# A change to a kernel

A Trainium2 kernel in raw Bass. Each change is traced through the code before it is run; then its result is given, and at the end why.

## The inputs

From the reference program:

~~~python
D_MODEL = 1024
BATCH = 1
SEQ = 256
DEPTH = 2
CTX_LEN = 256
GRID_W = 64
N_HEADS = 16
HEAD_DIM = D_MODEL // N_HEADS
D_FF = 2816
N_MIXERS = 2
NA_KH_MAX = 8
NA_KW = 16
NA_QC = 16
NA_KBW = 2 * NA_KW
CONV_W = 3
ROPE_BASE = 10000.0
N_MOD = 9
N_NA_LAYERS = (DEPTH + N_MIXERS - 1) // N_MIXERS
N_CONV_LAYERS = DEPTH // N_MIXERS
DN_ALPHA = (2.0 * DEPTH) ** 0.25
DN_BETA = (8.0 * DEPTH) ** -0.25
LN_EPS = 1e-6
N_META = 16
CHUNK = 128
PAD = CHUNK
ROPE_THETA = 10000.0
EPS = 1e-6
LB_FLOOR = 1e-30
RET_HEADS = 4
RET_DK = 128
RET_DV = 256
HG_HEADS = 8
HG_DK = 128
HG_DV = 128
DA_HEADS = 8
DA_DH = 64
DA_DV = 2 * DA_DH
N_BRANCH = 3
BRANCH_WIDTH = 1024
Q_BLOCK = 128
MASK_VALUE = -1e30
RET_QK_W = RET_HEADS * RET_DK
RET_V_W = RET_HEADS * RET_DV
HG_K_W = HG_HEADS * HG_DK
HG_V_W = HG_HEADS * HG_DV
DA_QK_W = DA_HEADS * 2 * DA_DH
DA_V_W = DA_HEADS * DA_DV
IN_WIDTH = sum(IN_SPLITS)
F32 = jnp.float32
_drawn_inputs = setup_inputs
def setup_inputs(seed=0):
    out = dict(first_inputs(seed))
    for name, value in second_inputs(seed + 1).items():
        if name != "x":
            out[name + "_2"] = value
    return out
def setup_inputs(seed=0):
    import zlib
    import numpy as np
    out = dict(_drawn_inputs(seed))
    spreads = {}
    factors = {'na_rpb': 26.951,
     'hg_lb_2': 13.119,
     'da_subln_g_2': 4.827,
     'norm_ffn_g_2': 2.842,
     'ffn_conv_b_2': 5.51,
     'norm_final_g_2': 8.114}
    for name, (base, spread) in spreads.items():
        noise = np.random.default_rng([zlib.crc32(name.encode()), seed]).standard_normal(out[name].shape)
        drawn = base * np.exp(spread * noise) if base else spread * noise
        out[name] = jnp.asarray(drawn.astype(out[name].dtype))
    for name, factor in factors.items():
        out[name] = (out[name] * factor).astype(out[name].dtype)
    return out
~~~

## The kernel

This version passes the check below. Parts that the changes do not touch are left out, as marked.

~~~python
from contextlib import ExitStack
import math
import numpy as np
import concourse.bass as bass
from concourse import mybir
F32 = mybir.dt.float32
F32R = mybir.dt.float32r
I32 = mybir.dt.int32
ALU = mybir.AluOpType
ACT = mybir.ActivationFunctionType
AX = mybir.AxisListType
P = 128
D = 1024
KT = D // P
F = 2816
FT = F // P
SEQ = 256
CTX = 256
N_META = 16
T1 = SEQ + CTX
# ... lines 21 to 23 left out
UW = 256
NSLOT = 4
SHALLOW = ((0, 4), (4, 4))
# ... lines 27 to 32 stand in the diff
HH = 8
DH = 8
ALPHA = (2.0 * DEPTH) ** 0.25
EPS = 1e-6
IN_W = 13312
TURN = 4
CHUNKS = ((0, 128), (128, 128), (256, 16))
LEVELS = (1, 2, 4, 8, 16, 32, 64)
# ... lines 41 to 108 left out
def gemm_steps(w):
    steps = []
    def add(name, units, src, layer=0, t0=0, T=SEQ, kch=SHALLOW, unroll=False):
        steps.append(dict(name=name, units=units, src=src, layer=layer, t0=t0, T=T, kch=kch, unroll=unroll))
    def plain(ap, col0=0):
        v = ap.rearrange("(k p) n -> p k n", p=P)
        def src(u, k0, nk):
# ... lines 116 to 119 left out
    def paired(ap, first, second):
        v = ap.rearrange("(k p) n -> p k n", p=P)
        def src(u, k0, nk):
            return [(v[:, k0:k0 + nk, bass.ds(at + P * u, P)], slice(0, nk), slice(x * P, (x + 1) * P))
                    for x, at in enumerate((first, second))]
        return src
    for layer in range(DEPTH):
        for r in range(3):
# ... lines 128 to 135 stand in the diff
                add("q", 4, plain(w["na_w_qkv"][0], 0), layer)
                add("k", 4, plain(w["na_w_qkv"][0], D), layer, T=T1)
                add("v", 4, plain(w["na_w_qkv"][0], 2 * D), layer, T=T1)
                add("res", 4, plain(w["na_w_out"][0]), layer)
                steps[-1]["r"] = r
# ... lines 141 to 146 left out
    for layer in range(DEPTH):
        w_in = w["w_in_2"][layer]
        for n, kinds in enumerate(((("store", 8, 0, 0), ("gate", 4, 2048, 16)),
# ... lines 150 to 159 left out
            steps[-1]["n"] = n
        add("add", 4, plain(w["w_out_2"][layer]), layer, T=T2)
        steps[-1]["rms"] = ("ffn_g", layer)
        add("conv", FT, paired(w["w_ffn_in_2"][layer], 0, F), layer, T=T2)
# ... lines 164 to 189 stand in the diff
    ctx = ExitStack()
    with ctx:
        def sem(name):
            return ctx.enter_context(nc.semaphore(name))
        base = 16512
        arena = nc.sbuf_usable_end - 64
        class Region:
            def __init__(self, at):
                self.at = at
            def take(self, name, shape, dt=F32):
                off = (self.at + 31) // 32 * 32
                size = 4 * int(np.prod(shape[1:]))
                self.at = off + size
                assert self.at <= arena, (name, self.at, arena)
                return nc.alloc_sbuf_tensor_at(name, shape, dt, offset=off)
        R = Region(base)
        raw = R.take("raw", [P, NSLOT, 4, UW])
        high = R.take("high", [P, NSLOT, 4, UW], F32R)
        low = R.take("low", [P, NSLOT, 4, UW], F32R)
        x_at = R.at
        X = R.take("X", [P, KT, T1])
        cols = R.take("cols", [P, NCOL])
        con1 = R.take("con1", [P, NC1])
# ... lines 213 to 218 stand in the diff
        common_end = R.at
        A = Region(common_end)
        XH = A.take("XH", [P, KT, T1], F32R)
        XL = A.take("XL", [P, KT, T1], F32R)
        inner = A.at
        GH = A.take("GH", [P, FT, T1], F32R)
        GL = A.take("GL", [P, FT, T1], F32R)
        A2 = Region(inner)
# ... lines 227 to 240 stand in the diff
        NV = A4.take("NV", [P, 4, D])
        NVT = A4.take("NVT", [P, KT, T1])
        TB = A4.take("TB", [P, NH, 6, GRID_W])
        NT = Region(A4.at - 4 * NH * 6 * GRID_W - 4 * KT * T1)
        SB = NT.take("SB", [P, 4, T1])
# ... lines 246 to 251 left out
        A5.at = max(A5.at, e1_end)
        con2 = Region(arena // 32 * 32 - 4 * NC2 - 32).take("con2", [P, NC2])
        B = Region(common_end)
# ... lines 255 to 270 left out
        MJ = B.take("MJ", [P, 8, T2])
        MG = B.take("MG", [P, 8, T2])
        assert B.at <= arena - 4 * NC2 - 96
        QB = Region(oh_at).take("QB", [P, KT, T2])
        QB1 = Region(x_at).take("QB1", [P, KT, T2])
        DEC = Region(x_at).take("DEC", [P, 3 * RH, T2])
        EX = Region(sx_at).take("EX", [P, KT, T2])
# ... lines 278 to 284 left out
        TN = Region(b_inner).take("TN", [P, KT, T2])
        PS = ctx.enter_context(nc.psum_tensor("PS", [P, 8, PW], F32))
        s_tokens = sem("tokens_loaded")
        s_out = sem("output_written")
        s_skew_out = sem("bias_skew_written")
# ... lines 290 to 299 stand in the diff
        s_gb = sem("conv_hidden_ready")
        s_hh = sem("hidden_high")
        s_hl = sem("hidden_low")
        s_adarow = sem("ada_row_ready")
        s_adacols = sem("ada_columns_turned")
        s_mod = sem("ada_columns_ready")
# ... lines 306 to 328 left out
        def rolled(s):
            return s["units"] > 4 and not s["unroll"]
        def slot_of(s, p, c):
            return (len(s["kch"]) * p + c) % NSLOT
        def ahead(s, i, p):
            nch = len(s["kch"])
            for c in range(nch):
# ... lines 336 to 342 stand in the diff
                        split(Q, slot, nk)
# ... lines 344 to 349 stand in the diff
                    two(i)
# ... lines 351 to 358 stand in the diff
            return ap.rearrange("p a t -> p (a t)")
        def bc(ap, n):
            return bass.AP(ap.tensor, ap.offset, [ap.ap[0], [0, n], *ap.ap[1:]])
        def sm(name, c=0):
            names = ("ag", "ag_", "gate", "gate_", "xg", "xb", "ab", "ab_", "lbm0", "lbm1", "olb0", "olb1",
                     "sub", "lam", "t0", "t1", "t2", "t3")
            at = names.index(name + "_" * c) * KT
            return small[:, at:at + KT]
        def smcol(name, n, c=0, w=1):
# ... lines 368 to 374 stand in the diff
            for k in (2 * v, 2 * v + 1):
                last = nc.tensor.matmul(PS[:, b, 0:T], ones[:], src[:, k, 0:T], start=(k == 0), stop=(k == KT - 1))
            return last
        def ones_sum(dst, src, n):
# ... lines 379 to 606 left out
        def da_pe(pe, layer, U_end):
# ... lines 608 to 616 left out
            for t in range(DU + 7):
# ... lines 618 to 627 left out
                if 6 <= t < DU + 6:
# ... lines 629 to 634 left out
                    for c in range(n + 1):
                        k0, kw = CHUNKS[c]
# ... lines 637 to 643 left out
                if 4 <= t < DU + 4:
# ... lines 645 to 650 left out
                    for c in range(n + 1):
                        k0, kw = CHUNKS[c]
# ... lines 653 to 744 left out
        Q_, CBT, K_ = MI[:, 0:8, :], MI[:, 8:16, :], MI[:, 16:24, :]
# ... lines 746 to 897 left out
        def left_exponents(pool, layer, n):
# ... lines 899 to 904 left out
            left, _, _ = halves((EX, MJ)[n % 2][:], LEVELS[n])
            cl, _, ref = halves(CBT, LEVELS[n])
# ... lines 907 to 945 left out
        def right_exponents(dve, layer, n):
# ... lines 947 to 952 left out
            _, er, _ = halves((EX, MJ)[n % 2][:], LEVELS[n])
            _, cr, ref = halves(CBT, LEVELS[n])
            nc.vector.tensor_tensor(er, cr, ref, ALU.subtract).then_inc(s_hr, 1)
        def level_operands(dve, layer, n):
            s = LEVELS[n]
            el, er, _ = halves((EX, MJ)[n % 2][:], s)
            kl, _, _ = halves(K_, s)
            _, qr, _ = halves(Q_, s)
            bl, br, _ = halves((QB, QB1)[n % 2][:], s)
# ... lines 962 to 966 left out
        def hg_dve(dve, link, layer):
            t, d, a, p = HT * layer, HDV * layer, HAC * layer, HPO * layer
            def pick(n):
# ... lines 970 to 975 left out
                for c, (t0, wd) in enumerate(CHUNKS):
                    mask = con2[0:wd, m:m + wd].bitcast(I32)
                    if n:
# ... lines 979 to 981 left out
                        src = PS[0:wd, level_bank(n - 1) + c, 0:HH * wd // 2]
# ... lines 983 to 1034 left out
                    nc.vector.tensor_tensor(OL[:, 2 * v:2 * v + 2, :], SY[:, v % 2, :, :],
                                            OH[:, 2 * v:2 * v + 2, :].bitcast(F32),
                                            ALU.subtract).then_inc(s_tail_low, 1)
# ... lines 1038 to 1043 stand in the diff
                for f in range(KT):
                    last = nc.tensor.transpose(PS[:, 2 * (n % 2) + f // 4, (f % 4) * P:(f % 4 + 1) * P],
                                               NVT[:, f, n * P:(n + 1) * P], ident)
                last.then_inc(s_nvt, 1)
            for u in range(2 * KT):
                if u >= 2:
                    pe.wait_ge(s_nr1, u - 1)
                src = NQ if u < KT else NK
# ... lines 1052 to 1083 left out
        def na_act(act):
# ... lines 1085 to 1091 left out
            for t in range(NU + 8):
                if 5 <= t < NU + 5:
# ... lines 1094 to 1097 left out
                    nc.scalar.copy(PT[:, u % 2, :], PS[:, 2 + u % 2, :]).then_inc(s_nc, 1)
# ... lines 1099 to 1103 left out
                if t >= 7 and (t - 7) % 4 == 3:
                    hp = (t - 7) // 4
                    act.wait_ge(s_no, 4 * hp + 4)
                    nc.scalar.copy(XH[:, hp, 0:SEQ], PS[:, 6 + hp % 2, 0:SEQ]).then_inc(s_no_high, 1)
# ... lines 1108 to 1164 left out
        def rms_act_pair(act, m, v, U_end):
            k = slice(2 * v, 2 * v + 2)
            if m:
                act.wait_ge(s_free, U_end + v - 1)
            nc.scalar.activation(rms_squares(m)[:, k, :], H[:, k, :], ACT.Square).then_inc(s_rsq, 1)
        def rms_act(act, m):
# ... lines 1171 to 1174 left out
            nc.scalar.activation(RS[:, 1, 0:T2], RS[:, 0, 0:T2], ACT.Exp, scale=-0.5).then_inc(s_rrd, 1)
            if m < 4:
                for k in range(0, KT, 2):
                    act.wait_ge(s_rmod, KT * m + k + 2)
                    nc.scalar.copy(NHh[:, k:k + 2, :], TN[:, k:k + 2, :]).then_inc(s_rxh, 1)
# ... lines 1180 to 1193 left out
        def _(sp):
# ... lines 1195 to 1198 left out
            def load(dst, loaded, parts):
                for src, ks, ns in parts:
                    sp.dma_start(dst[:, ks, ns], src).then_inc(loaded, 16)
            def load_ada(dst, loaded, n, c):
# ... lines 1203 to 1245 stand in the diff
        @block.tensor
        def _(pe):
# ... lines 1248 to 1274 stand in the diff
                    pe.wait_ge(s_mod, t)
                for j in range(4):
                    last = nc.tensor.matmul(PS[:, COL_BANK, 2 * TURN * j:2 * TURN * (j + 1)],
                                            adarow[:, j * P:(j + 1) * P], con1[:, C1["fold"]:C1["fold"] + 2 * TURN],
                                            start=True, stop=True)
# ... lines 1280 to 1286 stand in the diff
                name, T, t0 = s["name"], s["T"], s["t0"]
                if name == "res" and s["layer"] == 0 and s["r"] == 1:
# ... lines 1289 to 1301 left out
                def rows_ready(u, c, k_end):
                    if not rolled(s) and u:
                        return
                    if name in ("glu", "q", "cgate"):
                        pe.wait_ge(s_xl, 2 * norms + c + 1)
                    if s.get("after_rms"):
                        pe.wait_ge(s_rxl, 2 * rmss + c - 1)
                    if len(s["kch"]) > 2:
                        pe.wait_ge(s_hl, s["hid0"] + 2 - FT + k_end)
                    if name == "add" and len(s["kch"]) == 2:
                        pe.wait_ge(s_yl, 2 * s["layer"] + c + 1)
                    if name == "res" and s["r"] == 1 and s["layer"]:
                        pe.wait_ge(s_hl, s["hid0"] + 2 * c)
                def gemm_unit(u, p, S, slot0):
                    kch = s["kch"]
                    for c, (k0, nk) in enumerate(kch):
                        pe.wait_ge(s_low, S + c + 5)
                        rows_ready(u, c, k0 + nk)
                        if c == 0:
                            pe.wait_ge(s_free, s["U0"] + u + 1)
                        slot = (slot0 + c) % NSLOT
                        for j in range(2):
                            out = bank(p, j)[:, :, 0:T].rearrange("p a n -> p (a n)")
                            for k in range(nk):
                                wh = high[:, slot, k, j * P:(j + 1) * P]
                                wl = low[:, slot, k, j * P:(j + 1) * P]
                                xh, xl = mh[:, k0 + k, t0:t0 + T], ml[:, k0 + k, t0:t0 + T]
                                nc.tensor.matmul(out, wh, xh, start=(k0 + k == 0), stop=False)
                                nc.tensor.matmul(out, wh, xl, start=False, stop=False)
# ... lines 1331 to 1354 stand in the diff
                else:
                    if s.get("norm") and norms == 0:
# ... lines 1357 to 1362 stand in the diff
                            rms_pe_pair(pe, rmss, u - 1)
                if s.get("norm"):
                    sum_pair(3).then_inc(s_sum, 1)
                    for v in range(4):
                        pe.wait_ge(s_sq, 4 * norms + v + 1)
                        last = ones_pair(VAR_BANK, TQ, T, v)
                    last.then_inc(s_var, 1)
                    norms += 1
                    if norms == 6:
# ... lines 1372 to 1377 left out
                if name == "v":
                    na_pe(pe, U_end)
                if "mixer" in s:
                    (ret_pe, hg_pe, da_pe)[s["mixer"]](pe, s["layer"], U_end)
                    pe.wait_ge(s_ot, tail_count(s["layer"], s["mixer"]))
# ... lines 1383 to 1392 stand in the diff
                    act.wait_ge(s_modd, KT * m + k + 2)
                    T = T1 if m < 2 else SEQ
                    nc.scalar.copy(XH[:, k:k + 2, 0:T], TQ[:, k:k + 2, 0:T]).then_inc(s_xh, 1)
# ... lines 1396 to 1399 left out
                                         scale=sm("xg")[:, k:k + 1]).then_inc(s_res, 1)
            rows_due = None
# ... lines 1402 to 1419 stand in the diff
                        nc.scalar.activation(SG[:, p:p + 1, 0:T], bank(p, 0)[:, :, 0:T],
                                             ACT.Sigmoid).then_inc(s_act, 1)
                        act.wait_ge(s_free, U + 3)
                        nc.scalar.copy(GH[:, bass.ds(u, 1), 0:T], SG[:, p:p + 1, 0:T]).then_inc(s_hh, 1)
                    elif name == "cgate":
                        act.wait_ge(s_chunk, done)
                        act.wait_ge(s_free, U + 1)
                        nc.scalar.copy(SG[:, p:p + 1, 0:T], bank(p, 0)[:, :, 0:T]).then_inc(s_act, 1)
                    elif name == "bgate":
                        act.wait_ge(s_free, U + 3)
                        nc.scalar.copy(GH[:, bass.ds(2 * u, 2), 0:T],
                                       SG[:, p, :].rearrange("p (a t) -> p a t", a=2)).then_inc(s_hh, 1)
                    elif name in ("gate", "mgate"):
                        act.wait_ge(s_chunk, done)
                        nc.scalar.activation(gate_room(s, 2 * u), bank(p, 0, 2)[:, :, 0:T],
                                             ACT.Sigmoid).then_inc(s_act, 1)
                    elif name == "forget":
                        act.wait_ge(s_chunk, done)
                        ps = bank(p, 0, 2)[:, :, 0:T]
                        nc.scalar.activation(MI[:, bass.ds(8 + 2 * u, 2), :], ps, ACT.Sigmoid).then_inc(s_act, 1)
                        nc.scalar.activation(MI[:, bass.ds(16 + 2 * u, 2), :], ps, ACT.Sigmoid,
                                             scale=-1.0).then_inc(s_act, 1)
                    elif name == "conv":
                        act.wait_ge(s_chunk, done)
                        for j in range(2):
                            ft = FT * j + u
                            nc.scalar.activation(CB[:, 2 * p + j:2 * p + j + 1, :], bank(p, j)[:, :, 0:T], ACT.Identity,
                                                 bias=col("conv_b", s["layer"] * 2 * FT + ft),
                                                 scale=col("conv_w", (3 * s["layer"] + 2) * 2 * FT + ft)
                                                 ).then_inc(s_act, 1)
                        act.wait_ge(s_free, U + 3)
                        nc.scalar.activation(SG2[:, p:p + 1, :], CB[:, 2 * p:2 * p + 1, :],
                                             ACT.Sigmoid).then_inc(s_act, 1)
                        act.wait_ge(s_gb, s["gb0"] + u + 1)
                        nc.scalar.copy(G2H[:, bass.ds(u, 1), :], SG2[:, 2 + p:3 + p, :]).then_inc(s_hh, 1)
                    elif name == "add":
                        rms_act_pair(act, rmss, u, s["U0"] + 4)
                if name == "cgate":
                    act.wait_ge(s_hl, s["hid0"] + 2)
                between = None
                if rows_due is not None:
                    def between(m=rows_due):
                        residual_rows(m, SEQ)
                    rows_due = None
                if name == "gate" and s["tile"] == 16:
                    def between():
                        ret_decays(act, s["layer"])
# ... lines 1467 to 1483 stand in the diff
                    m = norms
                    for q in range(4):
                        k = slice(2 * q, 2 * q + 2)
# ... lines 1487 to 1492 left out
                    nc.scalar.activation(RS[:, 1, 0:T], RS[:, 0, 0:T], ACT.Exp, scale=-0.5).then_inc(s_rdev, 1)
# ... lines 1494 to 1516 left out
                if name == "branch" and s["n"] == 2:
                    for hf in range(2):
                        k = slice(4 * hf, 4 * hf + 4)
                        act.wait_ge(s_yadd, 8 * s["layer"] + 2 * hf + 6)
                        nc.scalar.copy(NHh[:, k, :], Y[:, k, :]).then_inc(s_yh, 1)
        @block.vector
        def _(dve):
# ... lines 1524 to 1528 left out
            norms = rmss = 0
            for _ in range(4):
                dve.sem_inc(s_low, 1)
            for _ in range(2):
                dve.sem_inc(s_free, 1)
            def split_low(S, slot, nk):
                dve.wait_ge(s_high, S + 1)
                nc.vector.tensor_tensor(low[:, slot, 0:nk, :], raw[:, slot, 0:nk, :],
                                        high[:, slot, 0:nk, :].bitcast(F32), ALU.subtract).then_inc(s_low, 1)
            def vectors(m, c):
                layer, r = divmod(m, 3)
                at = 9 * KT * layer + 3 * r * KT
                return [mod[:, c, at + x * KT:at + (x + 1) * KT] for x in range(3)]
            def columns(m):
                layer, r = divmod(m, 3)
                ng = (layer * 3 + r - 1) if m else None
                for c in range(2 if m < 2 else 1):
                    shift, scale, _ = vectors(m, c)
# ... lines 1547 to 1557 left out
            def modulate(m, src, T, before=None):
# ... lines 1559 to 1573 left out
                if before:
                    x_low(0)
                    rows(1)
                else:
                    rows(1)
# ... lines 1579 to 1590 stand in the diff
                at = slice(4 * TURN * t, 4 * TURN * (t + 1))
                bias = col("ada_b", 4 * TURN * t, 4 * TURN).rearrange("p (x j) -> p x j", j=4)
                dst = [mod[:, c, at].rearrange("p (x j) -> p x j", j=4) for c in range(2)]
                for c in range(2):
                    last = nc.vector.tensor_tensor(dst[c], parts[:, c], bias, ALU.add)
                last.then_inc(s_mod, 1)
            nc.vector.memset(epsc[:], EPS)
            nc.vector.memset(ones[:], 1.0).then_inc(s_ones, 1)
            nc.vector.memset(SCW[:], 0.0).then_inc(s_sc4, 1)
            dve.wait_ge(s_silu, 1)
            dve.wait_ge(s_sc4, 1)
            cin = cols[:, COLS["c"]:COLS["c"] + 2 * KT].rearrange("p (c k) -> p c k", c=2)
# ... lines 1603 to 1614 stand in the diff
            columns(0)
            dve.wait_ge(s_tokens, 48)
            modulate(0, X, T1)
            for s in steps:
                name, T = s["name"], s["T"]
                if name == "cgate":
# ... lines 1621 to 1627 stand in the diff
                        dve.wait_ge(s_chunk, done)
                        if u == 0:
                            dve.wait_ge(s_res, KT * (norms + 1))
# ... lines 1631 to 1637 left out
                        last.then_inc(s_free, 1)
                    elif name in ("q", "k", "v"):
                        dve.wait_ge(s_chunk, done)
                        ps = bank(p, 0, 2)[:, :, 0:T]
                        tiles = bass.ds(2 * u, 2)
                        if name == "q":
                            nc.vector.tensor_scalar(NQ[:, tiles, :], ps, HD ** -0.5, None, ALU.mult).then_inc(s_free, 1)
                        else:
                            nc.vector.tensor_copy((NK if name == "k" else NVT)[:, tiles, :], ps).then_inc(s_free, 1)
                    elif name == "cgate":
                        f = bass.ds(u, 1)
                        dve.wait_ge(s_act, s["act0"] + u + 1)
                        nc.vector.tensor_tensor(UP[:, f, 1:SEQ + 1], SG[:, p:p + 1, 0:T],
                                                bank(p, 1)[:, :, 0:T], ALU.mult).then_inc(s_free, 1)
                        dve.wait_ge(s_free, U + 3)
# ... lines 1653 to 1662 left out
                    elif name == "bgate":
                        dve.wait_ge(s_chunk, done)
                        dve.wait_ge(s_hl, s["hid0"] + u + 1)
                        nc.vector.tensor_tensor(SG[:, p, :].rearrange("p (a t) -> p a t", a=2),
                                                CV[:, bass.ds(2 * u, 2), :],
                                                bank(p, 0, 2)[:, :, 0:T], ALU.mult).then_inc(s_free, 1)
                    elif name == "store":
                        dve.wait_ge(s_chunk, done)
                        dst = MJ[:, bass.ds(2 * u, 2), :] if s["tile"] == 24 else MI[:, bass.ds(s["tile"] + 2 * u, 2), :]
                        nc.vector.tensor_copy(dst, bank(p, 0, 2)[:, :, 0:T]).then_inc(s_free, 1)
                    elif name == "gate":
                        dve.wait_ge(s_act, s["act0"] + u + 1)
                        d = gate_room(s, 2 * u)
                        nc.vector.tensor_tensor(d, d, bank(p, 0, 2)[:, :, 0:T], ALU.mult).then_inc(s_free, 1)
                    elif name in ("forget", "mgate"):
                        n = 2 if name == "forget" else 1
                        dve.wait_ge(s_act, s["act0"] + n * (u + 1))
                        dve.wait_ge(s_free, U + 2)
                        dve.sem_inc(s_free, 1)
                        if name == "forget":
                            hg_gates(dve, link, s["layer"], 2 * u)
                    elif name == "branch":
                        dve.wait_ge(s_chunk, done)
# ... lines 1686 to 1688 left out
                        nc.vector.tensor_tensor(dst[:, f, :], MG[:, f, :], ps, ALU.mult).then_inc(s_free, 1)
                        if s["n"]:
                            dve.wait_ge(s_free, U + 3)
                            nc.vector.tensor_tensor(Y[:, f, :], Y[:, f, :], MG[:, f, :], ALU.add).then_inc(s_yadd, 1)
                    elif name == "add":
                        dve.wait_ge(s_chunk, done)
                        f = bass.ds(2 * u, 2)
                        nc.vector.tensor_tensor(H[:, f, :], H[:, f, :], bank(p, 0, 2)[:, :, 0:T],
                                                ALU.add).then_inc(s_free, 1)
                    elif name == "conv":
                        for j in range(2):
                            ft = FT * j + u
                            ps = bank(p, j)
                            dve.wait_ge(s_act, s["act0"] + 3 * u + j + 1)
                            for tap in (1, 0):
# ... lines 1704 to 1711 left out
                                else:
                                    ins.then_inc(s_mid if j == 0 else s_free, 1)
                        dve.wait_ge(s_act, s["act0"] + 3 * u + 3)
# ... lines 1715 to 1717 left out
                        dve.wait_ge(s_hl, s["hid0"] + u + 1)
                        nc.vector.tensor_tensor(SG2[:, 2 + p:3 + p, :], SG2[:, p:p + 1, :],
                                                CB[:, 2 * p + 1:2 * p + 2, :], ALU.mult).then_inc(s_gb, 1)
                def glu_hidden(u, p):
                    sg = SG[:, p:p + 1, 0:T]
                    dve.wait_ge(s_act, s["act0"] + u + 1)
                    nc.vector.tensor_tensor(sg, sg, bank(p, 0)[:, :, 0:T], ALU.mult).then_inc(s_mid, 1)
                    dve.wait_ge(s_mid, s["mid0"] + u + 1)
                    nc.vector.tensor_tensor(sg, sg, bank(p, 1)[:, :, 0:T], ALU.mult).then_inc(s_free, 1)
                between = None
                if name == "gate" and s["tile"] == 32:
# ... lines 1729 to 1751 stand in the diff
                    m = norms
                    dve.wait_ge(s_sum, m + 1)
                    for q in range(4):
                        k = slice(2 * q, 2 * q + 2)
# ... lines 1756 to 1761 stand in the diff
                    link(nc.vector.tensor_scalar(sm("xg"), col("ln_g", m * KT, KT), al, None, ALU.mult))
                    link(nc.vector.tensor_scalar(sm("xb"), col("ln_b", m * KT, KT), al, None, ALU.mult))
# ... lines 1764 to 1791 left out
        def _(pool):
            pool.sem_inc(s_hl, 1)
            pool.sem_inc(s_hl, 1)
# ... lines 1795 to 1804 left out
            def hidden_low(s, u, p):
                name, T = s["name"], s["T"]
                pool.wait_ge(s_hh, s["hid0"] + u + 1)
# ... lines 1808 to 1817 left out
                nc.gpsimd.tensor_tensor(out, x, h.bitcast(F32), ALU.subtract).then_inc(s_hl, 1)
            for s in steps:
                U_end = s["U0"] + s["units"]
# ... lines 1821 to 1828 left out
                if s["name"] == "res" and s["layer"] == 0 and s["r"] == 0:
# ... lines 1830 to 1832 left out
                    for j in range(6):
                        pool.wait_ge(s_free, U_end + 3 + j)
                        for rp in range(2):
                            src = bass.AP(rpb_skew.tensor, (1 - rp + j) * RPB_W + GRID_W - 1,
# ... lines 1837 to 1884 left out
~~~

## The check

Each version is built for the chip and then run in the instruction-level simulator with its race detector on. The run must end, and the outputs must be finite and agree with the reference within bounds. A version can fail by a data race, a semaphore race, a deadlock, NaN or inf, wrong values, a read of memory that it has not written, or a refusal by the build. The simulator fills memory that was never written with NaN and refuses most reads of bytes that still belong to an earlier tile.

## Change 1, to the kernel above

~~~diff
--- before.py
+++ after.py
@@ -27,6 +27,8 @@
 DEEP = ((0, 4), (4, 4), (8, 4), (12, 4), (16, 3), (19, 3))
 ADA = DEPTH * 9 * D // PW
 ADA_FIRST = 4
+ADA_PARTS = 4 * (ADA - ADA_FIRST)
+ADA_HOSTS = ((0, 32, 80), (44, 24, 24), (68, 16, 16), (84, 4, 8))
 NH, HD = 16, 64
 GRID_W, GRID_H = 64, SEQ // 64
 RH = 4
@@ -128,8 +130,7 @@
             T = T1 if (layer, r) == (0, 0) else SEQ
             if r != 1:
                 half = 0 if r == 0 else 1
-                add("glu", FT, paired(w["ffn_w_in"][layer, half], 0, F), layer, T=T)
-                steps[-1]["with_ada"] = (layer, r) == (0, 0)
+                add("glu", FT, paired(w["ffn_w_in"][layer, half], 0, F), layer, T=T, unroll=(layer, r) == (0, 0))
                 add("res", 4, plain(w["ffn_w_out"][layer, half]), layer, T=T, kch=DEEP)
                 steps[-1]["r"] = r
             elif layer == 0:
@@ -164,26 +165,19 @@
         steps[-1]["after_rms"] = True
         add("add", 4, plain(w["w_ffn_out_2"][layer]), layer, T=T2, kch=DEEP)
         steps[-1]["rms"] = ("mix_g", layer + 1) if layer + 1 < DEPTH else ("final_g", 0)
-    U, Q, S = 0, 4 * ADA_FIRST, 0
+    U, S = 0, 0
     for s in steps:
-        s["U0"], s["Q0"], s["S0"] = U, Q, S
+        s["U0"], s["S0"] = U, S
         U += s["units"]
-        Q += s["units"] * len(s["kch"])
         S += s["units"] * len(s["kch"])
-        if s.get("with_ada"):
-            Q += 4 * (ADA - ADA_FIRST)
     return steps, S
-def ada_after(u):
-    n = ADA - ADA_FIRST
-    return range(ADA_FIRST + u * n // FT, ADA_FIRST + (u + 1) * n // FT)
-def ada_mix(s):
-    Q = s["Q0"]
-    for u in range(s["units"]):
-        yield "unit", u, Q
-        Q += 2
-        for n in ada_after(u):
-            yield "panel", n, Q
-            Q += 4
+def part_hosts():
+    return [S0 + x * n // parts for S0, n, parts in ADA_HOSTS for x in range(parts)]
+HOST = part_hosts()
+def ada_parts(S):
+    return [A for A in range(ADA_PARTS) if HOST[A] == S] if isinstance(S, int) else ()
+def turn_host(t):
+    return HOST[4 * TURN * t - 1]
 RPB_W = 128
 def two_block_kernel(nc, w, tokens, meta, cols_d, const1_d, const2_d, rpb_d, rpb_skew, out_d):
     steps, n_chunks = gemm_steps(w)
@@ -213,6 +207,7 @@
         ones = R.take("ones", [P, P])
         mod = R.take("mod", [P, 2, DEPTH * 9 * KT])
         small = R.take("small", [P, 40 * KT])
+        rs_at = (R.at + 31) // 32 * 32
         RS = R.take("RS", [P, 2, T1])
         epsc = R.take("epsc", [P, 2])
         dst = R.take("dst", [P, 4, 4])
@@ -227,14 +222,22 @@
         TC = A2.take("TC", [P, KT, T1])
         TQ = A2.take("TQ", [P, KT, T1])
         E1 = Region(A.at)
+        e1_at = (A.at + 31) // 32 * 32
         SG = E1.take("SG", [P, 2, T1])
         SC0 = 2 * (TURN - 1)
         SCW = E1.take("SCW", [P, KT, SC0 + 32])
+        adarow = E1.take("adarow", [P, T1])[:]
         e1_end = E1.at
         A3 = Region(inner)
         raw0 = A3.take("raw0", [P, 4 * ADA_FIRST, 4, UW])
         scf = A3.take("scf", [P, 4 * 2 * KT])
-        adarow = RS[:, 0, :]
+        parts_at = [Region(at).take(f"part{q}", [P, 4, UW]) for q, at in enumerate(
+            [inner + 4 * T1 * f for f in (16, 18, 20, FT + 16, FT + 18, FT + 20)]
+            + [inner + 4 * T1 * 2 * FT - 4 * 4 * UW])]
+        parts_at += [Region(e1_at).take("part_sg", [P, 4, UW]), Region(rs_at).take("part_rs", [P, 4, UW])]
+        TAIL, PSG, PRS = 6, 7, 8
+        part_slot = [A % 6 if A < 80 else (PSG, PRS)[A % 2] if A < 104 else (PSG, TAIL)[A % 2]
+                     for A in range(ADA_PARTS)]
         A4 = Region(inner)
         NQ = A4.take("NQ", [P, KT, SEQ])
         NK = A4.take("NK", [P, KT, T1])
@@ -290,10 +293,12 @@
         s_bias = sem("bias_loaded")
         s_ones = sem("ones_set")
         s_raw = [sem(f"raw_slot{q}_loaded") for q in range(NSLOT)]
+        s_part = [sem(f"ada_slot{q}_loaded") for q in range(len(parts_at))]
         s_raw0 = [sem(f"raw_first_panel{n}_loaded") for n in range(ADA_FIRST)]
         s_high = sem("high_chunks")
         s_low = sem("low_chunks")
         s_chunk = sem("chunks_multiplied")
+        s_ada = sem("ada_parts_multiplied")
         s_free = sem("units_evacuated")
         s_act = sem("act_epilogue")
         s_mid = sem("dve_epilogue_steps")
@@ -336,7 +341,7 @@
                 S = s["S0"] + 2 * nch * i + nch * p + c + 3
                 if not isinstance(S, int) or S < n_chunks:
                     yield S, slot_of(s, p, c + 3), s["kch"][c + 3][1] if c + 3 < nch else 4
-        def behind(eng, s, split, epilogue, between=None):
+        def behind(eng, s, split, epilogue, between=None, after=None):
             def two(i, first=False):
                 for p in range(2):
                     for Q, slot, nk in ahead(s, i, p):
@@ -344,6 +349,8 @@
                     if first and not p and between:
                         between()
                     epilogue(2 * i + p, p)
+                    if after:
+                        after(2 * i + p)
             two(0, True)
             if rolled(s):
                 with eng.Fori(1, s["units"] // 2) as i:
@@ -351,8 +358,20 @@
             else:
                 for i in range(1, s["units"] // 2):
                     two(i)
-        def mix_chunks(s):
-            return [Q + c for kind, _, Q in ada_mix(s) if kind == "unit" for c in range(2)]
+        def unit_of(S):
+            s = next(s for s in reversed(steps) if s["S0"] <= S)
+            return s["U0"] + (S - s["S0"]) // len(s["kch"])
+        def previous(A):
+            return next((B for B in range(A - 1, -1, -1) if part_slot[B] == part_slot[A]), None)
+        issue = []
+        for A in range(ADA_PARTS):
+            before = previous(A)
+            due = HOST[before] + 4 if before is not None else {PSG: 47, PRS: 47, TAIL: 71}.get(part_slot[A], 1)
+            issue.append(max([due] + issue[-1:]))
+        assert all(at <= HOST[A] + 4 for A, at in enumerate(issue))
+        def issued_after(S):
+            return [A for A in range(ADA_PARTS) if issue[A] == S] if isinstance(S, int) else ()
+        turn_unit = [None] + [unit_of(turn_host(t)) for t in range(1, ADA // TURN)]
         def col(name, n=0, w=1):
             return cols[:, bass.ds(COLS[name] + n, w)]
         def flat(ap):
@@ -368,7 +387,7 @@
             names = ("ag", "ag_", "gate", "gate_", "xg", "xb", "ab", "ab_", "lbm0", "lbm1", "olb0", "olb1",
                      "sub", "lam", "t0", "t1", "t2", "t3")
             return small[:, bass.ds(names.index(name + "_" * c) * KT + n, w)]
-        SUM_BANK, VAR_BANK, COL_BANK = 4, 5, 6
+        SUM_BANK, VAR_BANK, COL_BANK, ROW_BANK = 4, 5, 6, 7
         def bank(p, j, n=1):
             return PS[:, 2 * p + j:2 * p + j + n, :]
         def ones_pair(b, src, T, v):
@@ -1038,6 +1057,7 @@
         NU = 4 * KT
         def na_pe(pe, U_end):
             pe.wait_ge(s_free, U_end + 2)
+            pe.wait_ge(s_mod, ADA // TURN)
             for n in range(4):
                 if n >= 2:
                     pe.wait_ge(s_nvc, n - 1)
@@ -1203,43 +1223,37 @@
                 for x, src in enumerate(ada_src(n, c)):
                     d = dst[:, 2 * x:2 * x + 2, :].rearrange("p a n -> p (a n)")
                     sp.dma_start(d, src).then_inc(loaded, 16)
-            def slot_free(Q, s):
-                mixed = mix_chunks(steps[0])
-                if s is steps[0] and Q - NSLOT in mixed:
-                    sp.wait_ge(s_low, mixed.index(Q - NSLOT) + 5)
-                elif s is steps[0] and Q >= s["Q0"] + NSLOT:
-                    sp.wait_ge(s_chunk, Q + 1)
-                elif s is not steps[0] and isinstance(Q, int) and Q < s["Q0"] + NSLOT and s is steps[1]:
-                    sp.wait_ge(s_chunk, Q + 1)
-                elif s is not steps[0]:
-                    sp.wait_ge(s_low, Q - 4 * ADA + 1)
-            def load_unit(s, i, p):
+            def load_part(A):
+                slot, before = part_slot[A], previous(A)
+                if before is not None:
+                    sp.wait_ge(s_ada, 4 * ADA_FIRST + before + 1)
+                elif slot == PSG:
+                    sp.wait_ge(s_hl, FT + 2)
+                elif slot == TAIL:
+                    sp.wait_ge(s_chunk, steps[2]["S0"] + 4)
+                elif slot < 3:
+                    sp.wait_ge(s_ada, 4 * ADA_FIRST)
+                load_ada(parts_at[slot], s_part[slot], ADA_FIRST + A // 4, A % 4)
+            def load_unit(s, u, p, S0):
                 for c, (k0, nk) in enumerate(s["kch"]):
-                    Q, slot = s["Q0"] + len(s["kch"]) * (2 * i + p) + c, slot_of(s, p, c)
-                    slot_free(Q, s)
-                    load(raw[:, slot], s_raw[slot], s["src"](2 * i + p, k0, nk))
+                    S, slot = S0 + c, slot_of(s, p, c)
+                    if not isinstance(S, int) or S >= NSLOT:
+                        sp.wait_ge(s_low, S + 1)
+                    load(raw[:, slot], s_raw[slot], s["src"](u, k0, nk))
+                    for A in issued_after(S):
+                        load_part(A)
             for n in range(ADA_FIRST):
                 for c in range(4):
                     load_ada(raw0[:, 4 * n + c], s_raw0[n], n, c)
             for s in steps:
-                if s.get("with_ada"):
-                    for kind, n, Q in ada_mix(s):
-                        if kind == "unit":
-                            for c, (k0, nk) in enumerate(s["kch"]):
-                                slot_free(Q + c, s)
-                                load(raw[:, (Q + c) % NSLOT], s_raw[(Q + c) % NSLOT], s["src"](n, k0, nk))
-                        else:
-                            for c in range(4):
-                                slot_free(Q + c, s)
-                                load_ada(raw[:, (Q + c) % NSLOT], s_raw[(Q + c) % NSLOT], n, c)
-                elif rolled(s):
+                nch = len(s["kch"])
+                if rolled(s):
                     with sp.Fori(0, s["units"] // 2) as i:
                         for p in range(2):
-                            load_unit(s, i, p)
+                            load_unit(s, 2 * i + p, p, s["S0"] + nch * (2 * i + p))
                 else:
-                    for i in range(s["units"] // 2):
-                        for p in range(2):
-                            load_unit(s, i, p)
+                    for u in range(s["units"]):
+                        load_unit(s, u, u % 2, s["S0"] + nch * u)
             sp.wait_ge(s_modd_final, KT)
             sp.dma_start(out_d, TN[:, :, N_META:T2]).then_inc(s_out, 16)
             sp.wait_ge(s_out, 16)
@@ -1248,27 +1262,26 @@
             for _ in range(4):
                 pe.sem_inc(s_chunk, 1)
             norms = rmss = 0
-            def ada_panel(n, Q):
+            def ada_part(n, c):
                 t, x = divmod(n, TURN)
-                if x == 0 and t >= 2:
-                    pe.wait_ge(s_adarow, t - 1)
                 if n < ADA_FIRST:
-                    pe.wait_ge(s_raw0[n], 128)
-                for h in range(2):
-                    for g in range(4):
-                        k = 4 * h + g
-                        c, part = k // 2, slice(2 * (k % 2), 2 * (k % 2) + 2)
-                        if n >= ADA_FIRST and k % 2 == 0:
-                            pe.wait_ge(s_raw[(Q + c) % NSLOT], raw_count(Q + c))
-                        src = raw0[:, Q + c, part, :] if n < ADA_FIRST else raw[:, (Q + c) % NSLOT, part, :]
-                        last = nc.tensor.matmul(PS[32 * g:32 * g + 32, SUM_BANK + t % 2, :],
-                                                SCW[:, k, SC0 - 2 * x:SC0 - 2 * x + 32],
-                                                src.rearrange("p a n -> p (a n)"), start=(x == 0 and h == 0),
-                                                stop=(x == TURN - 1 and h == 1))
-                        if k % 2:
-                            last.then_inc(s_chunk, 1)
-            def raw_count(Q):
-                return 32 * ((Q - 4 * ADA_FIRST) // NSLOT + 1)
+                    src = raw0[:, 4 * n + c]
+                    if c == 0:
+                        pe.wait_ge(s_raw0[n], 128)
+                else:
+                    A = 4 * (n - ADA_FIRST) + c
+                    src = parts_at[part_slot[A]]
+                    pe.wait_ge(s_part[part_slot[A]], 32 * part_slot[:A + 1].count(part_slot[A]))
+                    if x == 0 and c == 0:
+                        pe.wait_ge(s_adarow, t)
+                for y in range(2):
+                    k = 2 * c + y
+                    h, g = divmod(k, 4)
+                    last = nc.tensor.matmul(PS[32 * g:32 * g + 32, ROW_BANK, :],
+                                            SCW[:, k, SC0 - 2 * x:SC0 - 2 * x + 32],
+                                            src[:, 2 * y:2 * y + 2, :].rearrange("p a n -> p (a n)"),
+                                            start=(x == 0 and h == 0), stop=(x == TURN - 1 and h == 1))
+                last.then_inc(s_ada, 1)
             def ada_columns(t):
                 pe.wait_ge(s_adarow, t + 1)
                 if t:
@@ -1280,7 +1293,8 @@
                 last.then_inc(s_adacols, 1)
             pe.wait_ge(s_sc4, 3)
             for n in range(ADA_FIRST):
-                ada_panel(n, 4 * n)
+                for c in range(4):
+                    ada_part(n, c)
             pe.wait_ge(s_tokens, 48)
             ada_columns(0)
             for s in steps:
@@ -1331,24 +1345,13 @@
                                 last = nc.tensor.matmul(out, wl, xh, start=False,
                                                         stop=(c == len(kch) - 1 and k == nk - 1))
                         last.then_inc(s_chunk, 1)
+                        for A in ada_parts(S + c):
+                            ada_part(ADA_FIRST + A // 4, A % 4)
                 def sum_pair(v):
                     pe.wait_ge(s_free, s["U0"] + v + 3)
                     return ones_pair(SUM_BANK, X, T, v)
                 U_end, nch = s["U0"] + s["units"], len(s["kch"])
-                if s.get("with_ada"):
-                    due = None
-                    for kind, n, Q in ada_mix(s):
-                        if kind == "unit":
-                            gemm_unit(n, n % 2, 2 * n, Q % NSLOT)
-                            if due is not None:
-                                ada_columns(due)
-                                due = None
-                        else:
-                            ada_panel(n, Q)
-                            if n % TURN == TURN - 1:
-                                due = n // TURN
-                    ada_columns(due)
-                elif rolled(s):
+                if rolled(s):
                     with pe.Fori(0, s["units"] // 2) as i:
                         for p in range(2):
                             gemm_unit(2 * i + p, p, s["S0"] + nch * (2 * i + p), slot_of(s, p, 0))
@@ -1357,6 +1360,8 @@
                         pe.wait_ge(s_ones, 1)
                     for u in range(s["units"]):
                         gemm_unit(u, u % 2, s["S0"] + nch * u, slot_of(s, u % 2, 0))
+                        if s["U0"] + u - 1 in turn_unit:
+                            ada_columns(turn_unit.index(s["U0"] + u - 1))
                         if u and s.get("norm"):
                             sum_pair(u - 1)
                         if u and s.get("rms"):
@@ -1383,10 +1388,9 @@
         @block.scalar
         def _(act):
             norms = rmss = 0
-            def split_high(S, slot, nk, mixed=None):
-                Q = S + 4 * ADA if mixed is None else mixed[S]
-                act.wait_ge(s_raw[slot], 8 * (Q - slot) - 96)
-                act.wait_ge(s_chunk, Q + 1)
+            def split_high(S, slot, nk):
+                act.wait_ge(s_raw[slot], 8 * (S - slot) + 32)
+                act.wait_ge(s_chunk, S + 1)
                 nc.scalar.copy(high[:, slot, 0:nk, :], raw[:, slot, 0:nk, :]).then_inc(s_high, 1)
             def split_x_high(m):
                 for k in range(0, KT, 2):
@@ -1402,18 +1406,14 @@
             act.wait_ge(s_tokens, 16)
             cin = cols[:, COLS["c"]:COLS["c"] + 2 * KT]
             nc.scalar.activation(scf[:, 0:2 * KT], cin, ACT.Sigmoid).then_inc(s_silu, 1)
-            mixed = mix_chunks(steps[0]) + [steps[1]["Q0"] + x for x in range(3)]
-            def split_mixed(first, end):
-                for S in range(len(mixed)):
-                    if first <= mixed[S] < end:
-                        split_high(S, mixed[S] % NSLOT, 4, mixed)
-            split_mixed(4 * ADA_FIRST, 4 * ADA_FIRST + 3)
+            for S in range(3):
+                split_high(S, S, 4)
             split_x_high(0)
             for s in steps:
                 name, T = s["name"], s["T"]
                 def epilogue(u, p):
                     U = s["U0"] + u
-                    done = s["Q0"] + len(s["kch"]) * (u + 1) + 4
+                    done = s["S0"] + len(s["kch"]) * (u + 1) + 4
                     if name == "glu":
                         act.wait_ge(s_hl, s["hid0"] + u + 1)
                         act.wait_ge(s_chunk, done)
@@ -1467,17 +1467,7 @@
                 if name == "store" and s["tile"] == 24:
                     def between():
                         hg_logs(act, s["layer"])
-                if s.get("with_ada"):
-                    for kind, n, Q in ada_mix(s):
-                        split_mixed(Q + 3, Q + (5 if kind == "unit" else 7))
-                        if kind == "unit":
-                            act.wait_ge(s_hl, s["hid0"] + n + 1)
-                            act.wait_ge(s_chunk, Q + 6)
-                            nc.scalar.activation(SG[:, n % 2, :], bank(n % 2, 0)[:, 0, :], ACT.Sigmoid).then_inc(s_act, 1)
-                            act.wait_ge(s_free, s["U0"] + n + 3)
-                            nc.scalar.copy(GH[:, n, :], SG[:, n % 2, :]).then_inc(s_hh, 1)
-                else:
-                    behind(act, s, split_high, epilogue, between)
+                behind(act, s, split_high, epilogue, between)
                 if name == "gate" and s["tile"] == 32:
                     level_exps(act, s["layer"], 0)
                 if s.get("norm"):
@@ -1579,12 +1569,15 @@
                     x_low(0)
                 x_low(1)
             def ada_rows(t):
-                dve.wait_ge(s_chunk, ada_chunk(TURN * t + TURN - 1) + 8)
+                dve.wait_ge(s_ada, 4 * TURN * (t + 1))
                 if t:
                     dve.wait_ge(s_adacols, t)
-                nc.vector.tensor_copy(adarow, PS[:, SUM_BANK + t % 2, :]).then_inc(s_adarow, 1)
-            def ada_chunk(n):
-                return 4 * n if n < ADA_FIRST else next(Q for kind, x, Q in ada_mix(steps[0]) if (kind, x) == ("panel", n))
+                nc.vector.tensor_copy(adarow, PS[:, ROW_BANK, :]).then_inc(s_adarow, 1)
+            def ada_turns(U):
+                if U in turn_unit:
+                    ada_rows(turn_unit.index(U))
+                if U - 1 in turn_unit:
+                    ada_modulation(turn_unit.index(U - 1))
             def ada_modulation(t):
                 dve.wait_ge(s_adacols, t + 1)
                 parts = PS[:, COL_BANK, 0:8 * TURN].rearrange("p (j x c) -> p c x j", j=4, c=2)
@@ -1603,12 +1596,8 @@
             sig = scf[:, 0:2 * KT].rearrange("p (c k) -> p c k", c=2)
             for c in range(2):
                 nc.vector.tensor_tensor(SCW[:, :, SC0 + c], cin[:, c, :], sig[:, c, :], ALU.mult).then_inc(s_sc4, 1)
-            mixed = mix_chunks(steps[0]) + [steps[1]["Q0"] + x for x in range(3)]
-            def split_mixed(first, end):
-                for S in range(len(mixed)):
-                    if first <= mixed[S] < end:
-                        split_low(S, mixed[S] % NSLOT, 4)
-            split_mixed(4 * ADA_FIRST, 4 * ADA_FIRST + 3)
+            for S in range(3):
+                split_low(S, S, 4)
             ada_rows(0)
             ada_modulation(0)
             dve.wait_ge(s_mod, 1)
@@ -1621,7 +1610,7 @@
                     nc.vector.memset(UP[:, :, 0:SEQ + 2:SEQ + 1], 0.0)
                 def epilogue(u, p):
                     U = s["U0"] + u
-                    done = s["Q0"] + len(s["kch"]) * (u + 1) + 4
+                    done = s["S0"] + len(s["kch"]) * (u + 1) + 4
                     if name == "glu":
                         glu_hidden(u, p)
                     elif name == "res":
@@ -1729,23 +1718,11 @@
                     def between():
                         hg_cumulate(dve, link, s["layer"])
                         right_exponents(dve, s["layer"], 0)
-                if s.get("with_ada"):
-                    due = None
-                    for kind, n, Q in ada_mix(s):
-                        split_mixed(Q + 3, Q + (5 if kind == "unit" else 7))
-                        if kind == "unit":
-                            glu_hidden(n, n % 2)
-                            if due is not None:
-                                ada_modulation(due)
-                                due = None
-                        elif n % TURN == TURN - 1:
-                            due = n // TURN
-                            ada_rows(due)
-                    ada_modulation(due)
-                    dve.wait_ge(s_mod, ADA // TURN)
+                behind(dve, s, split_low, epilogue, between,
+                       (lambda u: ada_turns(s["U0"] + u)) if s["S0"] <= HOST[-1] else None)
+                if s is steps[0]:
+                    dve.wait_ge(s_mod, 2)
                     gates(0)
-                else:
-                    behind(dve, s, split_low, epilogue, between)
                 if name == "gate" and s["tile"] == 32:
                     level_operands(dve, s["layer"], 0)
                 if s.get("norm"):
@@ -1756,6 +1733,7 @@
                         nc.vector.scalar_tensor_tensor(TC[:, k, 0:T], bc(PS[:, SUM_BANK, 0:T], 2), -1.0 / D,
                                                        X[:, k, 0:T], ALU.mult, ALU.add).then_inc(s_cen, 1)
                     if m < 5:
+                        dve.wait_ge(s_mod, (6 * (m + 1) + 5) // TURN + 1)
                         columns(m + 1)
                         gates(m + 1)
                     al = ALPHA if m < 5 else 1.0
~~~

### Trace

1. Inventory, in diff order.
 - ADA_PARTS and ADA_HOSTS are added, and the first glu step is unrolled. The Q numbering and `ada_mix` go; `ada_parts(S)` and `turn_host(t)` arrive.
 - SBUF: `adarow` moves from RS to E1. Nine part buffers alias the GH/GL tails, SG and RS.
 - Semaphores: `s_part[0..8]` and `s_ada` are new. `s_chunk` no longer counts panels.
 - `behind` gains `after`; `issue` and `turn_unit` are new.
 - PSUM: the panels move from banks 4/5 to ROW_BANK 7 alone. `na_pe` waits for `s_mod` 9.
 - SP: `load_part` and a new `load_unit`.
 - PE: `ada_part` runs after each hosted chunk, and `ada_columns` runs one unit later.
 - ACT and DVE: plain `split_high`/`split_low` counts, `ada_rows` and `ada_modulation` through `ada_turns`, and `s_mod` waits at gates and columns.

2. Chunk numbering. glu has 22 units of 2 chunks: S 0..43. The DEEP res has 4 units of 6: 44..67. q is 68..75, k 76..83, v 84..91. ADA = 18432/512 = 36, so ADA_PARTS = 128 = 80+24+16+8. HOST covers every part.

3. Does the build assert hold? First parts have issue 1. A=6 is due at HOST[0]+4 = 4 and the limit is HOST[6]+4 = 6. A=80 and 81 are due at 47, limits 48 and 49. A=105 is due at 71, limit 73. A=122 is due at 84+4 = 88, limit 89. The assert holds.

4. Raw counts. `s_raw[slot]` is waited for at 8(S-slot)+32: 32 at S=0 and 64 at S=4, two 16-increments per load. SP waits for `s_low` >= S+1 from S=4, so S=4 needs 5, i.e. chunk 0 split. But `low` is also read by PE: `split_high` waits for `s_chunk` >= S+1 and `split_low` follows `s_high`, so chunk S-4 is multiplied before either is overwritten. These counts agree.

5. Part buffers. Each is 4·256·4 = 4096 B. Slots 0..2 lie at inner+32768..45056, inside raw0 (65536 B), and `sp.wait_ge(s_ada, 4 * ADA_FIRST)` = 16 covers all raw0 reads. Slots 3..5 start at inner+2048·38 = 77824, beyond raw0 and scf. GH/GL tiles 16..21 are written from unit 16, while A<80 ends at host 31, in unit 15. Those reads precede unit 16's chunks on PE, which ACT awaits. The early aliases are ordered.

6. `adarow` in E1 follows SG and SCW: 2048 B more. NCOL and NC1 are not printed, so no total can be formed. Its writer is `tensor_copy(adarow, PS[:, ROW_BANK, :])`, before any `ada_columns` read, by `s_adarow`.

7. The initial panels. PE runs 16 parts with `s_raw0` waits of 128 (4 parts × 2 DMAs × 16), giving `s_ada` = 16. DVE `ada_rows(0)` waits for 16 and raises `s_adarow` to 1. PE `ada_columns(0)` waits for 1. `s_adacols` = 1, then modulation. This start completes.

8. Parts of turn 1 are A=0..15 (n = 4..7). At A=0, n=4, so t=1 and PE waits for `s_adarow` >= 1: met. HOST[x] = 32x//80. Chunk 0 hosts x = 0,1,2; chunk 5 hosts 13,14. For chunk 6: 15·32 = 480, 480//80 = 6; 16·32 = 512, 512//80 = 6; 17·32 = 544, 544//80 = 6. So `ada_parts(6)` = [15, 16, 17].

9. A turn boundary therefore lies inside one chunk's list. Part 16 has n = 4+4 = 8, `divmod(8, 4)` = (2, 0), c = 0. The line `if x == 0 and c == 0: pe.wait_ge(s_adarow, t)` demands `s_adarow` >= 2. Who raises it to 2, and after what?

10. `turn_unit[1]` = `unit_of(HOST[15])` = `unit_of(6)` = 0 + 6//2 = 3. On DVE, `behind` runs `epilogue(2 * i + p, p)` and only then `after(2 * i + p)`. So `ada_rows(1)`, the second increment, follows the DVE epilogue of unit 3.

11. That epilogue is `glu_hidden(3)`, which waits for `s_act` >= act0+4. ACT's unit-3 sigmoid waits for `s_chunk` >= done = 0 + 2·(3+1) + 4 = 12. `s_chunk` starts at 4 from `pe.sem_inc` and gains one per chunk, so 12 means chunks 0..7 are multiplied.

12. Where is PE? `gemm_unit(3, 1, 6, ...)` with c=0 multiplies chunk 6, making `s_chunk` = 4+7 = 11, and enters `for A in ada_parts(S + c)` inside the c loop. Part 15 runs (`s_ada` = 32). Part 16 blocks on `s_adarow` 2. Chunk 7 is c=1 of the same loop, later in PE's own stream.

13. Can anything else free it? `s_adarow` is raised only in `ada_rows`. `s_chunk` is raised by the initial increments and `gemm_unit`; `ada_part` now raises `s_ada`. The base of `s_adarow` is zero, as `ada_columns(t)` waiting for t+1 confirms. TensorE matmuls start and complete in program order according to the Trainium skill's page "TensorE: Matmul & The Clock Gate", and the only reordering is weight loads pulled ahead, so chunk 7 cannot overtake the wait. The cycle is: PE part 16 -> DVE `ada_rows(1)` -> DVE epilogue 3 -> ACT sigmoid 3 -> PE chunk 7. It closes on every schedule.

14. Was that absent before? The old panels alternated banks 4 and 5, and waited for `s_adarow` t-1 only from t=2: at t=2 the value 1 was enough. They were also issued after whole units. With one ROW_BANK the wait became t, and panels sit mid-unit.

15. Other boundaries. A=32: 1024//80 = 12, A=31: 992//80 = 12; chunk 12 is the first of unit 6, the same cycle. A=48 is at chunk 19, the second of unit 9, after both of its chunks: that one would be satisfiable. A=64 is at 25, the second of unit 12: satisfiable too.

16. Columns. PE calls `ada_columns(1)` after unit 4's gemm, and DVE's modulation comes after epilogue 4. These match, but PE never reaches them.

17. Could a race be reported before the stop? Up to chunk 6, bank 7 is written only by PE and read by DVE in `ada_rows(0)`. The first start=True onto it after that read (A=0) waits for `s_adarow` 1, which closes that. `adarow` is rewritten only at `ada_rows(1)`, behind `s_adacols` 1. Nothing printed is unordered before the stall.

18. Forecast: the build's assert passes, the first six chunks run, and PE stalls at part 16 after chunk 6 with `s_chunk` 11 against 12 and `s_adarow` 1 against 2. This certain circular wait comes before anything in the later aliases, so a deadlock is the expected first failure.

Verdict before the run: it deadlocks (chance of passing: 3 in 100).

### Result

The version deadlocked.

~~~text
DeadlockException: Deadlock detected!
simulate(): machine quiescent with 56 timeline(s) still parked — deadlock:
  core 0 I-17196: parked on SemWait { wait: SyncWait { sync_type: semaphore, id: 124, ant_name: Some("chunks_multiplied"), wait_mode: sem_ge_imm, wait_value: Some(12), wait_reg: None }, receive_overhead_ns: 8 }
  core 0 I-20821: parked on SemWait { wait: SyncWait { sync_type: semaphore, id: 127, ant_name: Some("act_epilogue"), wait_mode: sem_ge_imm, wait_value: Some(4), wait_reg: None }, receive_overhead_ns: 7 }
  core 0 I-244: parked on SemWait { wait: SyncWait { sync_type: semaphore, id: 125, ant_name: Some("ada_parts_multiplied"), wait_mode: sem_ge_imm, wait_value: Some(33), wait_reg: None }, receive_overhead_ns: 0 }
  core 0 I-25255: parked on SemWait { wait: SyncWait { sync_type: semaphore, id: 130, ant_name: Some("hidden_high"), wait_mode: sem_ge_imm, wait_value: Some(4), wait_reg: None }, receive_overhead_ns: 35 }
[cut]
~~~

## Trying a fix

Steps 9 to 13 found it: part 16 waits for `s_adarow` 2 inside chunk 6. The message shows `chunks_multiplied` waited for at 12, `act_epilogue` at 4, `ada_parts_multiplied` at 33 (part 16's count) and `hidden_high` at 4; the rest is cut. Part 32 (chunk 12) and part 96 (chunk 60, unit 56..61) repeat it.

~~~diff
--- before.py
+++ after.py
@@ -29,5 +29,5 @@
 ADA_FIRST = 4
 ADA_PARTS = 4 * (ADA - ADA_FIRST)
-ADA_HOSTS = ((0, 32, 80), (44, 24, 24), (68, 16, 16), (84, 4, 8))
+ADA_HOSTS = ((0, 7, 16), (7, 6, 16), (13, 19, 48), (44, 16, 16), (61, 7, 8), (68, 16, 16), (84, 4, 8))
 NH, HD = 16, 64
 GRID_W, GRID_H = 64, SEQ // 64
~~~

The parts still total 128. Turn-opening parts 16, 32, 48, 64, 80, 96 and 112 now sit at chunks 7, 13, 19, 25, 44, 61 and 76, none before the last chunk of the unit whose epilogue precedes `ada_rows`. Part 79 stays at 31, and the issue assert holds: part 98 is due at 65, limit 66. The remaining risk is a race or overlap in the later aliases of SG, RS and the GL tail, whose other users are partly left out. Chance of passing: 72 in 100.

The patched version passed the check.

The run confirms that the deadlock is gone and that nothing else fails the check; the patched version was not run on a chip. The patch cures the fault and keeps one row bank. It gives up the even spread of parts, and PE may still wait at a turn's opening part for the epilogue of the unit just multiplied. Hosting the parts only at the last chunk of each unit, with `HOST` and `issue` to match, would be another place; it was not run. The one hunk was tested alone.

## Why change 1 failed

A wait can be met only if no increment that it counts depends on a later instruction of the same queue. That comes from the code, plus the program order of matmuls on the Trainium skill's page "TensorE: Matmul & The Clock Gate".

Before the change, a new turn went into the other of two banks, so it needed only the read of the turn before last, and panels never stood between the chunks of a unit.

On a chip this would hang too (not run).

The trace in hindsight. The forecast was right, by the real cause. Steps 8 to 13 decided it. One step has a false count: step 18 says "the first six chunks run"; chunks 0..6 are seven, as its own `s_chunk` of 11 = 4+7 shows. The result settles that the build's assert holds and that no race is reported before the stop.

Step 15 names the second instance, part 32, but stops at part 64. It leaves out part 96, which `HOST` placed at chunk 60, ahead of chunk 61 in the same unit of the DEEP res. The patched version moves all three. The space total for `adarow` in step 6 rested on sizes not printed; the run got past the build.

To carry over. When side work is moved between the chunks of one unit and its double-buffered PSUM bank becomes single, check for each turn boundary, in every step that hosts such work, whether the reader that frees the bank waits, directly or through other engines, for anything that comes later in the matmul queue; here it was the next chunk of the same unit.
